# A change to a kernel

A Trainium2 kernel in Tile. Each change is traced through the code before it is run; then its result is given, and at the end why.

## The inputs

From the reference program:

~~~python
D_MODEL = 1024
BATCH = 1
SEQ = 128
DEPTH = 2
DEC_BATCH = 1
DEC_SEQ = 512
PAST_LEN = 128
GRID_W = 64
N_MIXERS = 2
N_CONV_LAYERS = (DEPTH + 1) // 2
N_SSD_LAYERS = DEPTH // 2
CONV_WIDTH = 2 * D_MODEL
CONV_K = 31
SSD_INNER = 2 * D_MODEL
SSD_HEAD_DIM = 64
SSD_HEADS = SSD_INNER // SSD_HEAD_DIM
SSD_GROUPS = 4
D_STATE = 128
SSD_CONV_K = 5
CHUNK = 128
XBC_DIM = SSD_INNER + 2 * SSD_GROUPS * D_STATE
SSD_PROJ_DIM = SSD_INNER + XBC_DIM + 2 * SSD_HEADS
EPS = 1e-6
kernel_name = 'conv_ssd_hybrid_diffusion_step'
_drawn_inputs = setup_inputs
def setup_inputs(seed: int = 0) -> dict:
    key = jax.random.key(seed)
    ks = jax.random.split(key, 32)
    f32 = jnp.float32
    nc, ns = N_CONV_LAYERS, N_SSD_LAYERS
    def nrm(k, shape, s):
        return jax.random.normal(k, shape, f32) * s
    def dt_bias(k):
        dt = jnp.exp(jax.random.uniform(k, (ns, SSD_HEADS), f32, math.log(1e-3), math.log(1e-1)))
        return dt + jnp.log(-jnp.expm1(-dt))
    state_shape = (DEC_BATCH, ns, SSD_HEADS, SSD_HEAD_DIM, D_STATE)
    return {
        'x_prompt': nrm(ks[0], (BATCH, SEQ, D_MODEL), 1.0),
        'x_sample': nrm(ks[1], (DEC_BATCH, DEC_SEQ, D_MODEL), 1.0),
        'state_fwd': nrm(ks[2], state_shape, 0.5),
        'state_bwd': nrm(ks[3], state_shape, 0.5),
        'c': nrm(ks[4], (DEC_BATCH, D_MODEL), 1.0),
        'c_ctx': nrm(ks[5], (D_MODEL,), 1.0),
        'ada_w': nrm(ks[6], (DEPTH, D_MODEL, 3 * D_MODEL), 0.5 * D_MODEL ** -0.5),
        'ada_b': nrm(ks[7], (DEPTH, 3 * D_MODEL), 0.02),
        'norm_g': 1.0 + nrm(ks[8], (DEPTH, D_MODEL), 0.1),
        'conv_w_in': nrm(ks[9], (nc, D_MODEL, 3 * CONV_WIDTH), D_MODEL ** -0.5),
        'conv_b_in': nrm(ks[10], (nc, 3 * CONV_WIDTH), 0.02),
        'conv_w_dw': nrm(ks[11], (nc, CONV_K, CONV_WIDTH), CONV_K ** -0.5),
        'conv_b_dw': nrm(ks[12], (nc, CONV_WIDTH), 0.02),
        'conv_ln_g': 1.0 + nrm(ks[13], (nc, CONV_WIDTH), 0.1),
        'conv_ln_b': nrm(ks[14], (nc, CONV_WIDTH), 0.02),
        'conv_w_out': nrm(ks[15], (nc, CONV_WIDTH, D_MODEL), CONV_WIDTH ** -0.5),
        'ssd_w_in': nrm(ks[16], (ns, D_MODEL, SSD_PROJ_DIM), D_MODEL ** -0.5),
        'ssd_w_conv': nrm(ks[17], (ns, SSD_CONV_K, XBC_DIM), SSD_CONV_K ** -0.5),
        'ssd_b_conv': nrm(ks[18], (ns, XBC_DIM), 0.02),
        'ssd_dt_bias_f': dt_bias(ks[19]),
        'ssd_dt_bias_b': dt_bias(ks[20]),
        'ssd_a_log_f': jnp.log(jax.random.uniform(ks[21], (ns, SSD_HEADS), f32, 1.0, 16.0)),
        'ssd_a_log_b': jnp.log(jax.random.uniform(ks[22], (ns, SSD_HEADS), f32, 1.0, 16.0)),
        'ssd_d': 1.0 + nrm(ks[23], (ns, SSD_HEADS), 0.1),
        'ssd_norm_g': 1.0 + nrm(ks[24], (ns, SSD_INNER), 0.1),
        'ssd_w_out': nrm(ks[25], (ns, SSD_INNER, D_MODEL), SSD_INNER ** -0.5),
        'final_norm_g': 1.0 + nrm(ks[26], (D_MODEL,), 0.1),
    }
def setup_inputs(seed=0):
    import zlib
    import numpy as np
    out = dict(_drawn_inputs(seed))
    spreads = {}
    factors = {'conv_b_in': 8.0, 'conv_b_dw': 6.715, 'conv_ln_b': 8.0, 'ssd_d': 5.682}
    for name, (base, spread) in spreads.items():
        noise = np.random.default_rng([zlib.crc32(name.encode()), seed]).standard_normal(out[name].shape)
        drawn = base * np.exp(spread * noise) if base else spread * noise
        out[name] = jnp.asarray(drawn.astype(out[name].dtype))
    for name, factor in factors.items():
        out[name] = (out[name] * factor).astype(out[name].dtype)
    return out
~~~

## The kernel

This version passes the check below. Parts that the changes do not touch are left out, as marked.

~~~python
from contextlib import ExitStack
import concourse.bass as bass
import concourse.tile as tile
from concourse import mybir
from concourse._compat import with_exitstack
F32 = mybir.dt.float32
F32R = mybir.dt.float32r
I32 = mybir.dt.int32
AF = mybir.ActivationFunctionType
ALU = mybir.AluOpType
P = 128
NT = 640
NP = 128
HN = 320
KD = 8
EPS = 1e-6
CK = 31
NH = 32
NG = 4
PW = 642
_C = {}
_n = 0
for _name, _w in (
    ("ng0", 8), ("ng1", 8), ("fg", 8), ("ada_b", 48), ("cond", 16), ("w_c", 24 * 5), ("b_c", 24),
    ("sn_g", 16), ("dtb", 1), ("alog", 1), ("sel", 2), ("eye", 128), ("d", 32),
):
    _C[_name] = (_n, _n + _w)
    _n += _w
NCST = _n
# ... lines 30 to 34 left out
def trunk(ctx: ExitStack, tc: tile.TileContext, a: dict):
    nc = tc.nc
    PSUM = bass.MemoryType.PSUM
    gp = ctx.enter_context(tc.tile_pool(name="gp", bufs=1))
    dr = ctx.enter_context(tc.tile_pool(name="dr", bufs=1, space=bass.MemoryType.DRAM))
    V, S, G, T = nc.vector, nc.scalar, nc.gpsimd, nc.tensor
    cst = gp.tile([P, NCST], F32, name="cst")
    nc.sync.dma_start(out=cst, in_=a["cst"][:, 0:NCST])
    cst0 = []
    def c(name, i=0, n=1):
        o = _C[name][0] + i
        if o >= NCST:
            return cst0[0][:, o - NCST : o - NCST + n]
        return cst[:, o : o + n]
    eye = c("eye", 0, 128)
    ones = gp.tile([P, P], F32, name="ones")
    V.memset(ones, 1.0)
    junk = gp.tile([P, 1], F32, name="junk1")
    epsb = gp.tile([P, 1], F32, name="epsb")
    V.memset(epsb, EPS)
    x = []
    for k in range(KD):
        x.append(gp.tile([P, NT], F32, name=f"x{k}"))
    def split_w(src, n, sub, pool=gp, bufs=(2, 3, 3)):
        wf = pool.tile([P, 1024], F32, tag="wf", bufs=bufs[0], name="wf")
        nc.sync.dma_start(out=wf[:, :n], in_=src)
        wh = pool.tile([P, 1024], F32R, tag="wh", bufs=bufs[1], name="wh")
        S.copy(out=wh[:, :n], in_=wf[:, :n])
        wl = pool.tile([P, 1024], F32R, tag="wl", bufs=bufs[2], name="wl")
        sub.tensor_sub(out=wl[:, :n], in0=wf[:, :n], in1=wh[:, :n].bitcast(F32))
        return wh, wl
    ap_ctx = ctx.enter_context(ExitStack())
    ap = ap_ctx.enter_context(tc.tile_pool(name="ap", bufs=1))
    scz = ap.tile([P, KD, 32], F32, name="scz")
    V.memset(scz, 0.0)
    S.activation(out=scz[:, :, 0:2], in_=c("cond", 0, 16).rearrange("p (k c) -> p k c", c=2), func=AF.Silu)
    S.activation(out=junk, in_=scz[:, 0, 0:1], func=AF.Sqrt, scale=0.0, bias=epsb)
    mod = [gp.tile([P, 12, 2, 2], F32, name=f"mod{l}") for l in range(2)]
    def shift(l, k, cd):
        return mod[l][:, k, 0, cd : cd + 1]
    def gain(l, m, cd):
        return mod[l][:, 8 + m // 2, m % 2, cd : cd + 1]
    def ada_load(l, b, wtile, nk):
        ws = []
        for k0 in range(0, KD, nk):
            w = wtile("wa")
            nc.sync.dma_start(out=w[:, 0 : nk * 256], in_=a["w_ada"][12 * l + b, :, k0 * 256 : (k0 + nk) * 256])
            ws += [w[:, k * 256 : k * 256 + 256] for k in range(nk)]
        return l, b, ws
    def ada_products(ws, ps):
        for k, w in enumerate(ws):
            q = k % 4 * 32
            T.matmul(ps[q : q + 32, 0:256], lhsT=scz[:, k, :], rhs=w, start=k < 4, stop=k >= 4)
        row = ap.tile([P, 256], F32, tag="ada_row", bufs=2, name="ada_row")
        S.copy(out=row, in_=ps[:, 0:256])
        return row
    def ada_turn(row, ps):
        for j in range(2):
            T.matmul(ps[:, 2 * j : 2 * j + 2], lhsT=row[:, j * 128 : j * 128 + 128], rhs=c("sel", 0, 2), start=True, stop=True)
    def ada_bias(l, b, ps, act=False):
        if act:
            for j in range(2):
                S.activation(out=mod[l][:, b, j], in_=ps[:, 2 * j : 2 * j + 2], func=AF.Identity, bias=c("ada_b", 24 * l + 2 * b + j))
        else:
            V.tensor_tensor(out=mod[l][:, b], in0=ps.rearrange("p (j c) -> p j c", c=2), in1=c("ada_b", 24 * l + 2 * b, 2).unsqueeze(2).broadcast_to([P, 2, 2]), op=ALU.add)
    def ada_block(l, b, ws, ps):
        ada_turn(ada_products(ws, ps), ps[:, 256:260])
        ada_bias(l, b, ps[:, 256:260])
    gsc = [gp.tile([P, KD, 2], F32, name=f"gsc{l}") for l in range(2)]
    def ada_scale(l, k):
        S.activation(out=gsc[l][:, k, :], in_=mod[l][:, k, 1], func=AF.Identity, scale=c(f"ng{l}", k), bias=c(f"ng{l}", k))
    EVEN = ((0, HN, 0), (HN, NT, 0))
    ODD = ((0, 384, 0), (384, NT, 128))
    def dense(ps, wh, wl, wcol, hi, lo, first, last, banks=EVEN):
        ws, wls = wh[:, wcol : wcol + 128], wl[:, wcol : wcol + 128]
        for n, (w, h) in enumerate(((ws, hi), (wls, hi), (ws, lo))):
            for b, (t0, t1, at) in enumerate(banks):
                T.matmul(ps[:, b, at : at + t1 - t0], lhsT=w, rhs=h[:, t0:t1], start=first and n == 0, stop=last and n == 2)
    def dense_all(ps, wh, wl, tiles, wofs, banks=EVEN):
        nk = len(tiles)
        for b, (t0, t1, at) in enumerate(banks):
            for k, (hi, lo) in enumerate(tiles):
                ws, wls = wh[:, wofs[k] : wofs[k] + 128], wl[:, wofs[k] : wofs[k] + 128]
                for n, (w, t) in enumerate(((ws, hi), (ws, lo), (wls, hi))):
                    T.matmul(ps[:, b, at : at + t1 - t0], lhsT=w, rhs=t[:, t0:t1], start=k == 0 and n == 0, stop=k == nk - 1 and n == 2)
    SEGS = ((0, slice(0, 64)), (1, slice(64, HN)))
    def halves(t):
        return t.rearrange("p (b n) -> p b n", b=2)
    def gated_residual(l, m, ps):
        for cd, sl in SEGS:
            xv = halves(x[m])[:, :, sl]
            V.scalar_tensor_tensor(out=xv, in0=ps[:, :, sl], scalar=gain(l, m, cd), in1=xv, op0=ALU.mult, op1=ALU.add)
    FIVE = tuple((ch * 128, 128) for ch in range(5))
    def column_sums(ps, tiles, parts=FIVE):
        for i, (t0, nt) in enumerate(parts):
            for n, t in enumerate(tiles):
                last = T.matmul(ps[0:nt, i : i + 1], lhsT=t[:, t0 : t0 + nt], rhs=ones[:, 0:1], start=n == 0, stop=n == len(tiles) - 1)
        return last
    def spread(ps, col, parts=FIVE):
        for i, (t0, nt) in enumerate(parts):
            last = T.matmul(ps[:, t0 : t0 + nt], lhsT=col[0:nt, i : i + 1].broadcast_to([nt, P]), rhs=eye[0:nt, 0:nt], start=True, stop=True)
        return ps[:, 0 : parts[-1][0] + parts[-1][1]], last
    QN = 160
    def quarter_sums(ps, t, first, last):
        for q in range(4):
            T.matmul(ps[q * 32 : q * 32 + 32, :], lhsT=ones[:, 0:32], rhs=t[:, q * QN : q * QN + QN], start=first, stop=last)
    def quarter_rstd(ps, n, rqt):
        r = rqt("rq")
        S.activation(out=r, in_=ps, func=AF.Sqrt, scale=1.0 / n, bias=epsb)
        V.reciprocal(out=r, in_=r)
        return r
    def quarter_spread(ps, r):
        for q in range(4):
            T.matmul(ps[:, q // 2, q % 2 * QN : q % 2 * QN + QN], lhsT=eye[:, 32 * q : 32 * q + 1].broadcast_to([P, P]), rhs=r, start=True, stop=True)
        return ps[:, :, 0:HN]
    def hbuf(name, dt=F32R):
        return gp.tile([P, NT], dt, tag="hT", bufs=16, name=name)
    def modulate(l, k, t, o, sub=V, act=False):
        hi, lo = hbuf("h_hi"), hbuf("h_lo")
        for cd, sl in SEGS:
# ... lines 155 to 162 left out
        sub.tensor_sub(out=lo, in0=o, in1=hi.bitcast(F32))
        return hi, lo
    def keep_order(begun):
        prev = {}
        for ins in nc.cur_bb.bb.instructions[begun:]:
            e = str(ins.engine)
            if e in prev:
                tc.add_manual_dep(ins, prev[e], mybir.DependencyInfo(mybir.DependencyClass.NoSync, mybir.DependencyReason.DATA), reason="order")
            prev[e] = ins.name
    first = {}
    h = []
    pa_ctx = ExitStack()
    pp = ctx.enter_context(tc.tile_pool(name="l0ps", bufs=1, space=PSUM))
    def mm(name):
        return pp.tile([P, 2, 512], F32, tag="mm", bufs=2, name=name)
    tm_ctx = ctx.enter_context(ExitStack())
    tmp = tm_ctx.enter_context(tc.tile_pool(name="tm", bufs=1))
    cst0.append(tmp.tile([P, NCST0], F32, name="cst0"))
    px_ctx = ExitStack()
    px = px_ctx.enter_context(tc.tile_pool(name="xps", bufs=1, space=PSUM))
    with tc.tile_pool(name="sp", bufs=1) as sp, tc.tile_pool(name="sps", bufs=1, space=PSUM) as sps:
        def stt(name):
            return sp.tile([P, NT], F32, tag="st", bufs=11, name=name)
        def wat(name):
            return sp.tile([P, 1024], F32, tag="wa", bufs=12, name=name)
        def ada(k):
            ada_block(*ada_load(0, k, wat, 4), sps.tile([P, 512], F32, tag="ada", bufs=2, name="ada"))
            ada_scale(0, k)
        def product(k, xr):
            h.append(modulate(0, k, xr[k], stt("modo"), V, k % 2 == 1))
            for (g, ps), (wh, wl) in zip(first, wfirst):
                dense(ps, wh, wl, k * 128, *h[k], k == 0, k == 7)
        for k in range(KD):
            nc.sync.dma_start(out=x[k], in_=a["x"][:, k, :])
        rps = px.tile([P, 2, 512], F32, tag="x", bufs=1, name="rps")
        with tc.high_priority(offset=1000):
# ... lines 199 to 202 left out
            pr0 = quarter_spread(rps, quarter_rstd(rps[:, 0, 320:480], 1024, lambda name: sp.tile([P, QN], F32, name=name)))
            rs0 = stt("rs0")
            S.copy(out=halves(rs0), in_=pr0)
        S.activation(out=junk, in_=rs0[:, 0:1], func=AF.Sigmoid)
# ... lines 207 to 210 left out
        first = [(16, mm("u16_")), (0, mm("u0_")), (17, px.tile([P, 2, 512], F32, tag="x", bufs=1, name="u17_"))]
        nc.sync.dma_start(out=cst0[0], in_=a["cst"][:, NCST : NCST + NCST0])
        xr = []
# ... lines 214 to 219 left out
    with tc.tile_pool(name="l0", bufs=1) as lp:
        def cs(name, dt=F32):
            return lp.tile([P, NT], dt, tag="cs", bufs=32, name=name)
        ssum = lp.tile([P, 2, QN], F32, name="ssum")
        LAG = 10
        Z_AT = {5: (0,), 10: (1,), 13: (2,), 14: (3, 4), 15: (5, 6)}
        Z_END = list(range(7, 16))
# ... lines 227 to 230 left out
        def z_more(n):
            for _ in range(min(n, len(Z_END))):
                z_tile(Z_END.pop(0))
        ahead = []
        def in_tile(mt):
            while len(ahead) < 2 and order:
                m = order.pop(0)
                ahead.append((m, split_w(a["w_in1"][m], 1024, G)))
            m, (wh, wl) = ahead.pop(0)
            assert m == mt
            ps = mm(f"u{mt}_")
            dense_all(ps, wh, wl, h, [k * 128 for k in range(KD)])
            return ps
        cv = [None] * 16
        eb = []
        for i in range(3):
            t = lp.tile([P, 2, 30], F32, name=f"eb{i}")
            G.memset(t, 0.0)
            eb.append(t)
        def sigmoid(i, psg):
            sg = tmp.tile([P, NT], F32, tag="tm", bufs=2, name="sg")
            S.activation(out=halves(sg), in_=psg[:, :, 0:HN], func=AF.Sigmoid, bias=c("b_in", 16 + i))
            return sg
        def gate(i, sg, psa):
            v = tmp.tile([P, NT], F32, tag="v", bufs=4, name="v")
            V.scalar_tensor_tensor(out=halves(v), in0=psa[:, :, 0:HN], scalar=c("b_in", i), in1=halves(sg), op0=ALU.add, op1=ALU.mult)
            return i, v
        def w_dw(i, tap):
            return c("w_dw", i * CK + tap)
        def rows(t):
            return t.rearrange("p (r w) -> p r w", w=64)
        def conv(items, npool, final=False):
            order = sorted((t for t in range(CK) if t != 15), key=lambda t: -abs(t - 15))
            late, taps = order[:npool], order[npool:]
            accs = [cvp.tile([P, 1024], F32, tag="cva", bufs=2, name="cva")[:, 0:NT] for _ in items]
# ... lines 266 to 274 left out
            for (i, v), acc in zip(items, accs):
# ... lines 276 to 285 left out
                pr = lp.tile([P, 2, 15, 15], F32, tag="pr", bufs=1, name="seam")
# ... lines 287 to 292 left out
                for tap in late:
                    d = tap - 15
                    lo, hi = max(0, -d), min(64, 64 - d)
                    tp = lp.tile([P, 10, 52], F32, tag="tp", bufs=3, name="tp")
# ... lines 297 to 306 left out
        def ln_sums(i, ps):
            sq = tmp.tile([P, NT], F32, tag="tm", bufs=2, name="sq")
            S.activation(out=sq, in_=cv[i], func=AF.Square)
            for t, s in ((cv[i], 0), (sq, QN)):
                quarter_sums(ps[:, s : s + QN], t, True, True)
            if i:
                V.tensor_add(out=ssum, in0=ssum, in1=ps[:, 0 : 2 * QN].rearrange("p (a n) -> p a n", a=2))
            else:
                V.tensor_copy(out=ssum, in_=ps[:, 0 : 2 * QN].rearrange("p (a n) -> p a n", a=2))
        sz = [None] * 16
        def side(i):
            ps = mm("side")
            row = None
            if loaded:
                l, b, ws = loaded.pop(0)
                row = ada_products(ws, ps[:, 0, :])
            if i >= 0:
                ln_sums(i, ps[:, 1, :])
            if late:
                loaded.append(ada_load(*late.pop(0), cst_w, 2))
            return row and (l, b, row)
        def turned(sd, ps):
            if sd:
                l, b, row = sd
                ada_turn(row, ps[:, 0, HN : HN + 4])
                return lambda: ada_bias(l, b, ps[:, 0, HN : HN + 4])
            return lambda: None
        def gated(i):
            psg = in_tile(16 + i)
            sg = sigmoid(i, psg)
            sd = side(i - 6)
            psa = in_tile(i)
            bias = turned(sd, psa)
            item = gate(i, sg, psa)
            bias()
            return item
        def z_tile(j):
            ps = in_tile(32 + j)
            sz[j] = cs(f"sz{j}")
            S.activation(out=halves(sz[j]), in_=ps[:, :, 0:HN], func=AF.Silu, bias=c("b_in", 32 + j))
        def cst_w(name):
            return cs(name)
# ... lines 349 to 352 left out
        cvp = pa_ctx.enter_context(tc.tile_pool(name="cvps", bufs=1, space=PSUM))
# ... lines 354 to 371 left out
        def w_out1(depth):
            while len(wahead) < depth and worder:
                wahead.append(split_w(*worder.pop(0), G if len(worder) > 21 else V))
        def w_next():
            w_out1(2)
            return wahead.pop(0)
        z_more(1)
        pst = cvp.tile([P, 1024], F32, tag="cva", bufs=2, name="pst").rearrange("p (a n) -> p a n", a=2)
        for i in range(LAG, 16):
            sq = tmp.tile([P, NT], F32, tag="tm", bufs=2, name="sq")
# ... lines 382 to 387 left out
        mr = lp.tile([P, 2, QN], F32, name="mr")
        todo = []
        def then(ins):
            if todo:
                tc.add_manual_dep(ins.ins, todo[-1].ins.name, mybir.DependencyInfo(mybir.DependencyClass.NoSync, mybir.DependencyReason.DATA), reason="order")
            todo.append(ins)
        with tc.high_priority(offset=1000):
# ... lines 395 to 397 left out
            msq = lp.tile([P, QN], F32, name="msq")
# ... lines 399 to 403 left out
            mu = tmp.tile([P, NT], F32, tag="tm", bufs=2, name="mu")
            rl = tmp.tile([P, NT], F32, tag="tm", bufs=2, name="rl")
            pmr = [cvp.tile([P, 1024], F32, tag="cva", bufs=2, name="pmr").rearrange("p (b n) -> p b n", b=2) for _ in range(2)]
# ... lines 407 to 412 left out
        def normalise(i):
            t = cvp.tile([P, 1024], F32, tag="cva", bufs=2, name="cn")[:, 0:NT]
            then(V.tensor_sub(out=t, in0=cv[i], in1=mu))
            then(V.tensor_mul(out=t, in0=t, in1=rl))
            S.activation(out=t, in_=t, func=AF.Silu, scale=c("ln_g", i), bias=c("ln_b", i))
            scaled.append(t)
        def gate_z(i):
            then(V.tensor_mul(out=sz[i], in0=scaled[i], in1=sz[i]))
            hi = cs("y_hi", F32R) if i < 9 else hbuf("y_hi")
            S.copy(out=hi, in_=sz[i])
            lo = cs("y_lo", F32R)
            G.tensor_sub(out=lo, in0=sz[i], in1=hi.bitcast(F32))
            yh.append(hi)
            yl.append(lo)
        for i in range(17):
# ... lines 428 to 433 left out
            if i:
                gate_z(i - 1)
        S.activation(out=junk, in_=yh[15][:, 0:1].bitcast(F32), func=AF.Sqrt, scale=0.0, bias=epsb)
        def mo(name):
            return cvp.tile([P, 1024], F32, tag="cva", bufs=2, name=name).rearrange("p (b n) -> p b n", b=2)
        for k in range(KD):
            ada_scale(1, k)
        sqs = []
        for pi, (m0, nm) in enumerate(((0, 3), (3, 3), (6, 2))):
            if pi != 1:
                loaded += [ada_load(1, 8 + pi + b, cst_w if pi else lambda name: hbuf(name, F32), 2) for b in range(2)]
            pss = [(mm if pi == 0 and j < 2 or pi and j else mo)(f"o{m0 + j}_") for j in range(nm)]
            for kp in range(8):
                wh, wl = w_next()
# ... lines 448 to 451 left out
            for j in range(nm):
# ... lines 453 to 460 left out
                else:
                    sqs.append(sq)
        wfirst = [split_w(a["w_dt"], 1024, V), split_w(a["w_xbc"][0], 1024, V)]
        pgs = []
        def gates(n):
            for _ in range(n):
                if not pgs or len(pgs[-1][1]) == 2:
                    pgs.append((mo("ada"), []))
                l, b, ws = loaded.pop(0)
                pgs[-1][1].append((l, b, ada_products(ws, pgs[-1][0][:, len(pgs[-1][1]), :])))
        rps = mm("rps")
        gates(2)
        quarter_sums(rps[:, 0, HN : HN + QN], acc, True, False)
        for n, sq in enumerate(sqs):
            quarter_sums(rps[:, 0, HN : HN + QN], sq, False, n == 1)
        gates(2)
        rs1 = quarter_spread(rps, quarter_rstd(rps[:, 0, HN : HN + QN], 1024, lambda name: lp.tile([P, QN], F32, name=name)))
        for ps, blocks in pgs:
            for n, (l, b, row) in enumerate(blocks):
                ada_turn(row, ps[:, n, 256:260])
                ada_bias(l, b, ps[:, n, 256:260])
        first = [mm("dt"), mm("xs")]
        h = []
        xr = []
        for k in range(KD):
            xr.append(cs("xr"))
            V.tensor_mul(out=halves(xr[k]), in0=halves(x[k]), in1=rs1)
            h.append(modulate(1, k, xr[k], cs("modo"), V, k % 2 == 1))
            for ps, (wh, wl) in zip(first, wfirst):
                dense(ps, wh, wl, k * 128, *h[k], k == 0, k == 7, ODD)
    tm_ctx.close()
    ap_ctx.close()
    l1_ctx = ctx.enter_context(ExitStack())
    lp = l1_ctx.enter_context(tc.tile_pool(name="l1", bufs=1))
    if True:
        def t2k(name):
            return lp.tile([P, 656], F32, tag="xs", bufs=3, name=name)
        def tnt(name):
            return t2k(name)[:, 0:NT]
        def in_tile(name, src):
            ps = mm(name)
            wh, wl = split_w(src, 1024, V)
            dense_all(ps, wh, wl, h, [k * 128 for k in range(KD)], ODD)
            return ps
        up = []
        for i in range(2):
            t = lp.tile([P, 646], F32, name=f"up{i}")
# ... lines 508 to 512 left out
        def evacuate(ps):
            u = up[nup[0] % 2]
            nup[0] += 1
            S.copy(out=u[:, 2:130], in_=ps[:, 0, 0:NP])
            S.copy(out=halves(u[:, 132:644]), in_=ps[:, :, 128:384])
            return u
        msk = lp.tile([P, P], I32, name="msk")
        nc.sync.dma_start(out=msk, in_=a["msk"])
        colt = [lp.tile([P, 5, P], F32, name=f"cols{n}") for n in (1, 2)]
        cols1, cols2 = ([t[:, ch, :] for ch in range(5)] for t in colt)
        decb = lp.tile([P, P, 3], F32, name="decb")
        acd = dr.tile([P, 384], F32, name="acd")
        decd = dr.tile([P, 3], F32, name="decd")
        def at(back, ch, h):
            return 64 * back + 32 * (ch // 3) + h, ch % 3 * 128
        def tr(name):
            return lp.tile([P, NT], F32, tag="yhl", bufs=8, name=name)[:, 0:384]
        def chunks(t):
            return t.rearrange("p (c l) -> p c l", l=128)
        xr, rp, e, q, t, u, v, one = (tr(n) for n in ("xr", "rp", "e", "q", "t", "u", "v", "one"))
        G.memset(xr, 0.0)
        G.memset(one, 1.0)
        G.memset(chunks(one)[0:64, :, 0:1], 0.0)
        G.memset(chunks(one)[64:128, :, 127:128], 0.0)
        an = lp.tile([P, 1], F32, name="an")
        S.activation(out=an, in_=c("alog"), func=AF.Exp)
        pdt = first[0]
        for r in (0, 64):
            S.activation(out=xr[r : r + 32, :], in_=pdt[r : r + 32, 0, 0:384], func=AF.Identity, bias=c("dtb")[r : r + 32, :])
            V.tensor_scalar(out=xr[r + 32 : r + 64, 0:256], in0=pdt[r + 32 : r + 64, 1, 128:384], scalar1=c("dtb")[r + 32 : r + 64, :], scalar2=None, op0=ALU.add)
        first[1] = evacuate(first[1])
        pa_ctx.close()
        pq = ctx.enter_context(tc.tile_pool(name="l1ps", bufs=1, space=PSUM))
        V.scalar_tensor_tensor(out=e, in0=xr, scalar=-1.0, in1=xr, op0=ALU.mult, op1=ALU.min)
        S.activation(out=e, in_=e, func=AF.Exp)
        V.tensor_scalar(out=rp, in0=xr, scalar1=0.0, scalar2=None, op0=ALU.max)
        S.activation(out=v, in_=rp, func=AF.Exp, scale=-1.0)
        V.tensor_scalar(out=q, in0=e, scalar1=2.0, scalar2=None, op0=ALU.add)
        V.reciprocal(out=q, in_=q)
        V.tensor_mul(out=t, in0=e, in1=q)
        V.tensor_mul(out=t, in0=t, in1=t)
        V.tensor_scalar(out=u, in0=t, scalar1=1.0 / 17, scalar2=None, op0=ALU.mult)
        for n in (15, 13, 11, 9, 7, 5, 3):
            V.scalar_tensor_tensor(out=u, in0=u, scalar=1.0 / n, in1=t, op0=ALU.add, op1=ALU.mult)
        V.tensor_scalar(out=u, in0=u, scalar1=1.0, scalar2=2.0, op0=ALU.add, op1=ALU.mult)
        V.tensor_mul(out=q, in0=q, in1=u)
        V.tensor_mul(out=v, in0=v, in1=q)
        V.tensor_add(out=v, in0=v, in1=rp)
        S.activation(out=v, in_=v, func=AF.Ln)
        V.tensor_mul(out=e, in0=e, in1=q)
        V.tensor_add(out=e, in0=e, in1=rp)
        V.tensor_scalar(out=q, in0=e, scalar1=an, scalar2=-1.0, op0=ALU.mult, op1=ALU.mult)
        ac = rp
        V.tensor_tensor_scan(out=ac[0:64, :], data0=one[0:64, :], data1=q[0:64, :], initial=0.0, op0=ALU.mult, op1=ALU.add)
        V.tensor_tensor_scan(out=ac[64:128, ::-1], data0=one[64:128, ::-1], data1=q[64:128, ::-1], initial=0.0, op0=ALU.mult, op1=ALU.add)
        nc.sync.dma_start(out=acd, in_=ac)
        V.tensor_sub(out=chunks(t)[0:64], in0=chunks(ac)[0:64, :, 127:128].broadcast_to([64, 3, 128]), in1=chunks(ac)[0:64])
        V.tensor_sub(out=chunks(t)[64:128], in0=chunks(ac)[64:128, :, 0:1].broadcast_to([64, 3, 128]), in1=chunks(ac)[64:128])
        V.scalar_tensor_tensor(out=v, in0=xr, scalar=0.0, in1=v, op0=ALU.min, op1=ALU.add)
        V.tensor_sub(out=v, in0=ac, in1=v)
        ea = u
        S.activation(out=ea, in_=ac, func=AF.Exp)
        S.activation(out=t, in_=t, func=AF.Exp)
        V.tensor_mul(out=t, in0=t, in1=e)
        de = lp.tile([P, 3], F32, name="de")
        V.tensor_copy(out=de[0:64, :], in_=chunks(ea)[0:64, :, 127])
        V.tensor_copy(out=de[64:128, :], in_=chunks(ea)[64:128, :, 0])
        nc.sync.dma_start(out=decd, in_=de)
        nc.sync.dma_start(out=decb, in_=decd.unsqueeze(0).broadcast_to([P, P, 3]))
        for n, z in enumerate((v, ea, t, e)):
            pt = pq.tile([P, 512], F32, tag="b", bufs=3, name="pt")
            for ch in range(3):
                T.transpose(pt[:, ch * 128 : ch * 128 + 128], z[:, ch * 128 : ch * 128 + 128], eye)
            pv = pt[:, 0:384].rearrange("p (c d b h) -> p c d b h", c=3, d=2, b=2)
            cv_ = colt[n // 2][:, :, 64 * (n % 2) : 64 * (n % 2) + 64].rearrange("p c (d h) -> p c d h", d=2)
            S.copy(out=cv_[:, 0:3], in_=pv[:, :, :, 0, :])
            V.tensor_copy(out=cv_[:, 3:5], in_=pv[:, 0:2, :, 1, :])
        def xbc(name, j, tag, bufs):
            u = evacuate(in_tile(name, a["w_xbc"][j])) if j else first.pop()
            acc = lp.tile([P, PW], F32, tag=tag, bufs=bufs, name=name)
            S.activation(out=acc, in_=u[:, 0:PW], func=AF.Identity, scale=c("w_c", j * 5), bias=c("b_c", j))
            for d in range(1, 5):
                V.scalar_tensor_tensor(out=acc, in0=u[:, d : d + PW], scalar=c("w_c", j * 5 + d), in1=acc, op0=ALU.mult, op1=ALU.add)
            silu[name] = S.activation(out=acc, in_=acc, func=AF.Silu)
            return acc
        silu = {}
        def cofs(ch):
            return 0 if ch == 0 else 2 + ch * 128
        D8 = lambda ap: ap.rearrange("p (h q) -> p h q", h=8)
        def bc64(cols, o):
            return cols[:, o : o + 8].unsqueeze(2).broadcast_to([P, 8, 64])
        grp = {}
        def to_tokens(src, dst):
            for c0, c1 in ((1, 5), (0, 1)):
                pt = pq.tile([P, 512], F32, tag="tr", bufs=1, name="ptx")
                for ch in range(c0, c1):
                    T.transpose(pt[:, (ch - c0) * 128 : (ch - c0) * 128 + 128], src[:, cofs(ch) : cofs(ch) + 128], eye)
                S.copy(out=dst[:, c0:c1, :], in_=pt[:, 0 : (c1 - c0) * 128].rearrange("p (c n) -> p c n", n=128))
        def phase_x(g):
            xt = lp.tile([P, 5, 512], F32, tag="xt", bufs=2, name="xt")
            grp[g] = dict(xt=[xt[:, ch, :] for ch in range(5)])
            for j in range(4):
                xs = xbc("xs", 4 * g + j, "xs", 3)
                to_tokens(xs, xt[:, :, j * 128 : j * 128 + 128])
                yield
        def phase_bc(g):
            B = xbc("B", 16 + g, "bc", 2)
            Bt = lp.tile([P, 5, 128], F32, tag="Bt", bufs=1, name="Bt")
            to_tokens(B, Bt)
            yield
            C = xbc("C", 20 + g, "bc", 2)
            grp[g].update(B=B, Bt=Bt, C=C, silu=silu["C"])
            yield
        last_spread = {}
        def phase_z(g):
            zt = grp[g]["zt"] = lp.tile([P, 4, NT], F32, tag="zs", bufs=1, name="zs")
            for j in range(4):
                with ExitStack() as hold:
                    if g and j == 2:
                        hold.enter_context(tc.issue_after(last_spread[g - 1].ins))
                    ps = in_tile("pz", a["w_z"][4 * g + j])
                zh = halves(zt[:, j])
                S.activation(out=zh[:, :, 64:HN], in_=ps[:, :, 128:384], func=AF.Silu)
                S.activation(out=zh[:, :, 0:64], in_=ps[:, 0, 0:NP].rearrange("p (b n) -> p b n", b=2), func=AF.Silu)
                yield
        def phase_b(g):
# ... lines 639 to 641 left out
            for st, key, c0 in ((sf, "st_f", 1), (sb, "st_b", 4)):
                st[c0] = lp.tile([P, 512], F32, tag="st", bufs=6, name=f"{key}{c0}")
                nc.sync.dma_start(out=st[c0], in_=a[key][g])
            def chunk_state(ch, back):
                xw = lp.tile([P, 512], F32, tag="xw", bufs=2, name="xw")
                G.tensor_mul(out=D8(xw), in0=D8(xt[ch]), in1=bc64(cols2[ch], 32 * back + o8))
                ps = pq.tile([P, 512], F32, tag="b", bufs=3, name="pst")
                T.matmul(ps, lhsT=Bt[:, ch, :], rhs=xw, start=True, stop=True)
                return ps
            def chain(step, back):
                st = sb if back else sf
                ch = 4 - step if back else 1 + step
                nx = ch - 1 if back else ch + 1
                ps = chunk_state(ch, back)
                st[nx] = lp.tile([P, 512], F32, tag="st", bufs=6, name="stn")
                r, col = at(back, ch, o8)
                dec = decb[:, r : r + 8, col // 128].unsqueeze(2).broadcast_to([P, 8, 64])
                G.tensor_mul(out=D8(st[nx]), in0=D8(st[ch]), in1=dec)
                V.tensor_add(out=st[nx], in0=st[nx], in1=ps)
            def spare(name):
                return pq.tile([P, 512], F32, tag="b", bufs=3, name=name) if g < 3 else pq.tile([P, 512], F32, tag="tr", bufs=1, name=name)
            def final_prompt(back):
                ps = chunk_state(0, back)
                o = lp.tile([P, 512], F32, tag="st", bufs=6, name="stp")
                S.copy(out=o, in_=ps)
                nc.sync.dma_start(out=a["o_st"][back, g], in_=o)
            def decays(ch):
                gfs = []
                for hq in range(2):
                    gf = lp.tile([P, 512], F32, tag="gf", bufs=5, name="gf").rearrange("p (h n) -> p h n", h=4)
                    gb = lp.tile([P, 512], F32, tag="gf", bufs=5, name="gb").rearrange("p (h n) -> p h n", h=4)
                    for back, gt in enumerate((gf, gb)):
                        o = 32 * back + o8 + 4 * hq
                        r, col = at(back, ch, o8 + 4 * hq)
                        nc.sync.dma_start(out=gt, in_=acd[r : r + 4, col : col + 128].unsqueeze(0).broadcast_to([P, 4, 128]))
                        G.tensor_sub(out=gt, in0=gt, in1=cols1[ch][:, o : o + 4].unsqueeze(2).broadcast_to([P, 4, 128]))
                    V.copy_predicated(out=gf, mask=msk.unsqueeze(1).broadcast_to([P, 4, 128]), data=gb)
                    with ExitStack() as hold:
                        if True:
                            hold.enter_context(tc.issue_after(grp[g]["silu"].ins))
                        S.activation(out=gf, in_=gf, func=AF.Exp)
                    gfs.append(gf)
                return gfs
            def chunk_y(ch, gfs):
                l0 = cofs(ch)
                pcb = pq.tile([P, 512], F32, tag="b", bufs=3, name="pcb")
                T.matmul(pcb[:, 0:128], lhsT=B[:, l0 : l0 + 128], rhs=C[:, l0 : l0 + 128], start=True, stop=True)
                for gf in gfs:
                    V.tensor_mul(out=gf, in0=gf, in1=pcb[:, 0:128].unsqueeze(1).broadcast_to([P, 4, 128]))
                cbd = lp.tile([P, 1], F32, tag="cbd", bufs=2, name="cbd")
                V.scalar_tensor_tensor(out=pcb[:, 128:256], in0=pcb[:, 0:128], scalar=1.0, in1=eye, op0=ALU.mult, op1=ALU.mult, accum_out=cbd)
                co = lp.tile([P, 8], F32, tag="co", bufs=2, name="co")
                V.scalar_tensor_tensor(out=co, in0=cols2[ch][:, 96 + o8 : 104 + o8], scalar=cbd, in1=c("d", o8, 8), op0=ALU.mult, op1=ALU.add)
                y = lp.tile([P, 512], F32, tag="y", bufs=2, name="y")
                G.tensor_mul(out=D8(y), in0=D8(xt[ch]), in1=co.unsqueeze(2).broadcast_to([P, 8, 64]))
                if ch:
                    for st, o in ((sf, 64 + o8), (sb, 96 + o8)):
                        po = pq.tile([P, 512], F32, tag="b", bufs=3, name="po")
                        T.matmul(po, lhsT=C[:, l0 : l0 + 128], rhs=st[ch], start=True, stop=True)
                        yo = lp.tile([P, 512], F32, tag="yo", bufs=2, name="yo")
                        V.tensor_mul(out=D8(yo), in0=D8(po), in1=bc64(cols1[ch], o))
                        G.tensor_add(out=y, in0=y, in1=yo)
                py = pq.tile([P, 512], F32, tag="b", bufs=3, name="py")
# ... lines 705 to 707 left out
                yt = lp.tile([P, 512], F32, tag="yo", bufs=2, name="yt")
                S.copy(out=yt, in_=py)
                pt = spare("pty")
                for j in range(4):
                    T.transpose(pt[:, j * 128 : j * 128 + 128], y[:, j * 128 : j * 128 + 128], eye)
                V.tensor_add(out=yt, in0=yt, in1=pt)
                zt = grp[g]["zt"]
                if ch:
# ... lines 716 to 729 left out
            for j in range(4):
                for lst in (yh, yl):
                    lst.append(lp.tile([P, NT], F32R, tag="yhl", bufs=8, name="yhl") if g < 3 else hbuf("yhl"))
            def normalised(sides):
# ... lines 734 to 736 left out
                for j in range(4):
                    sqs = []
                    for b in sides:
                        sqs.append(lp.tile([P, 512], F32, tag="xw", bufs=2, name="ysq"))
# ... lines 741 to 745 left out
                r = lp.tile([P, QN], F32, tag="rq", bufs=1, name="rq")[rows]
                S.activation(out=r, in_=sums[rows], func=AF.Sqrt, scale=1.0 / 512, bias=epsb[rows])
                V.reciprocal(out=r, in_=r)
                for b in sides:
                    for q in (2 * b, 2 * b + 1):
                        last_spread[g] = T.matmul(ps[b][:, q % 2 * QN : q % 2 * QN + QN], lhsT=eye[rows, 32 * q : 32 * q + 1].broadcast_to([rows.stop - rows.start, P]), rhs=r, start=True, stop=True)
                for j in range(4):
                    t = zt[:, j]
                    for b in sides:
                        sl = slice(b * HN, b * HN + HN)
                        V.scalar_tensor_tensor(out=t[:, sl], in0=t[:, sl], scalar=c("sn_g", 4 * g + j), in1=ps[b][:, 0:HN], op0=ALU.mult, op1=ALU.mult)
                    S.copy(out=yh[j][:, tok], in_=t[:, tok])
                    V.tensor_sub(out=yl[j][:, tok], in0=t[:, tok], in1=yh[j][:, tok].bitcast(F32))
                    yield
            order = (4, 3, 2, 1, 0) if g < 3 else (4, 3, 0, 2, 1)
            gfs = decays(order[0])
            for n, ch in enumerate(order):
                if n < 3:
                    chain(n, 1)
# ... lines 765 to 774 left out
        def out2(g):
            yh, yl = grp[g]["yh"], grp[g]["yl"]
            for mp in range(4):
                wh, wl = split_w(a["w_out2"][g, mp], 1024, G)
                for j in range(2):
                    ps = mm("o2")
                    dense_all(ps, wh, wl, list(zip(yh, yl)), [k * 256 + j * 128 for k in range(4)])
                    gated_residual(1, 2 * mp + j, ps)
                yield
        AHEAD = 1000
        PRE = True
        def rest(*gens):
            for g in gens:
                for _ in g:
                    pass
        rest(phase_x(0))
        for g in range(NG):
            rest(phase_bc(g))
            rest(phase_z(g))
            if g:
                rest(out2(g - 1))
            with tc.high_priority(offset=AHEAD):
                rest(phase_b(g))
            if g < 3:
                rest(phase_x(g + 1))
        yh, yl = grp[3]["yh"], grp[3]["yl"]
        w = {}
        for mp in range(4):
            if mp < 3:
                wh, wl = split_w(a["w_out2"][3, mp], 1024, V)
                for k in range(4):
                    w[k, mp] = wh[:, k * 256 : k * 256 + 256], wl[:, k * 256 : k * 256 + 256]
                continue
            wf = gp.tile([P, 1024], F32, tag="wf", bufs=2, name="wf")
            nc.sync.dma_start(out=wf, in_=a["w_out2"][3, mp])
            for kp in range(2):
                wh, wl = hbuf("wh3")[:, 0:512], hbuf("wl3")[:, 0:512]
                S.copy(out=wh, in_=wf[:, kp * 512 : kp * 512 + 512])
                V.tensor_sub(out=wl, in0=wf[:, kp * 512 : kp * 512 + 512], in1=wh.bitcast(F32))
                for k in range(2):
                    w[2 * kp + k, mp] = wh[:, k * 256 : k * 256 + 256], wl[:, k * 256 : k * 256 + 256]
        parts = ((0, 128), (128, 128), (256, 64))
        for b in (1, 0):
            tok = slice(b * HN, b * HN + HN)
            acc = lp.tile([P, HN], F32, tag="xs", bufs=3, name="acc")
            for m in range(KD):
                ps = mm("o2")[:, 0, 0:HN]
                for k in range(4):
                    wh, wl = (z[:, m % 2 * 128 : m % 2 * 128 + 128] for z in w[k, m // 2])
                    for n, (wt, t) in enumerate(((wh, yh[k]), (wh, yl[k]), (wl, yh[k]))):
                        T.matmul(ps, lhsT=wt, rhs=t[:, tok], start=k == 0 and n == 0, stop=k == 3 and n == 2)
                for cd, sl in SEGS:
                    xv = x[m][:, tok][:, sl]
                    V.scalar_tensor_tensor(out=xv, in0=ps[:, sl], scalar=gain(1, m, cd), in1=xv, op0=ALU.mult, op1=ALU.add)
                if m == 0:
                    S.activation(out=acc, in_=x[m][:, tok], func=AF.Square)
                else:
                    sq = lp.tile([P, HN], F32, tag="xs", bufs=3, name="sq")
# ... lines 833 to 835 left out
            ps = pq.tile([P, 512], F32, tag="b", bufs=3, name="rps")
            column_sums(ps[:, 384:387], [acc, sq], parts)
            rc = gp.tile([P, 5], F32, tag="rc", bufs=1, name="rc")
            for p, cols in ((P, slice(0, 2)), (64, slice(2, 3))):
                S.activation(out=rc[0:p, cols], in_=ps[0:p, 384:387][:, cols], func=AF.Sqrt, scale=1.0 / 1024, bias=epsb[0:p])
                V.reciprocal(out=rc[0:p, cols], in_=rc[0:p, cols])
            rs, _ = spread(ps, rc, parts)
            for k in range(KD):
                o = lp.tile([P, 512], F32, tag="st", bufs=6, name="fo")[:, 0:HN]
                V.scalar_tensor_tensor(out=o, in0=x[k][:, tok], scalar=c("fg", k), in1=rs, op0=ALU.mult, op1=ALU.mult)
                nc.sync.dma_start(out=a["o_y"][:, k, tok], in_=o)
def layout(inp):
    import numpy as np
# ... lines 849 to 857 left out
    wo = f["conv_w_out"][0].reshape(8, 2, P, 1024)
    for i, (m0, nm) in enumerate(((0, 3), (3, 3), (6, 2))):
        z[f"w_out1_{i}"] = con(wo[:, :, :, m0 * 128 : (m0 + nm) * 128].transpose(0, 2, 1, 3)).reshape(8, P, 2 * nm * 128)
    wi = f["ssd_w_in"][0]
    z["w_xbc"] = con(wi[:, 2048:5120].reshape(KD, P, 24, 128).transpose(2, 1, 0, 3)).reshape(24, P, 1024)
    z["w_z"] = con(wi[:, 0:2048].reshape(KD, P, 16, 128).transpose(2, 1, 0, 3)).reshape(16, P, 1024)
    def rows4(v):
        return np.concatenate([v[0:32], v[0:32], v[32:64], v[32:64]])
# ... lines 866 to 871 left out
    def put(name, arr):
        lo, hi = _C[name]
        cs[: arr.shape[0], lo:hi] = arr
    def cols(v):
        return v.reshape(-1, P).T
# ... lines 877 to 900 left out
OUTS = {"o_y": (P, KD, NT), "o_st": (2, NG, P, 512)}
def unlayout(o_y, o_st):
    import numpy as np
    y = np.ascontiguousarray(o_y.transpose(2, 1, 0)).reshape(2, HN, 1024)
    st = np.ascontiguousarray(o_st.reshape(2, NG, P, 8, 64).transpose(0, 1, 3, 4, 2)).reshape(2, 1, 1, NH, 64, 128)
    return (
        np.ascontiguousarray(y[:, :64]).reshape(1, NP, 1024),
        np.ascontiguousarray(y[:, 64:]).reshape(1, NT - NP, 1024),
        st[0],
        st[1],
    )
def kernel(**inputs):
# ... lines 913 to 917 left out
    for n, v in arrays.items():
        aps[n] = nc.dram_tensor(n, v.shape, mybir.dt.from_np(v.dtype), kind="ExternalInput").ap()
    for n, s in OUTS.items():
        aps[n] = nc.dram_tensor(n, s, F32, kind="ExternalOutput").ap()
# ... lines 922 to 926 left out
~~~

## The check

Each version is built for the chip and then run in the instruction-level simulator with its race detector on. The run must end, and the outputs must be finite and agree with the reference within bounds. A version can fail by a data race, a semaphore race, a deadlock, NaN or inf, wrong values, a read of memory that it has not written, or a refusal by the build. The simulator fills memory that was never written with NaN and refuses most reads of bytes that still belong to an earlier tile. Tile gives a tile its slot at its first write; tiles of one tag take their slots in the order in which the code first writes them, while other ready work may be reordered; a deadlock over slots is found when the kernel is built.

## Change 1, to the kernel above

~~~diff
--- before.py
+++ after.py
@@ -13,6 +13,7 @@
 NP = 128
 HN = 320
 KD = 8
+WB, GF = (2, 2, 3), 7
 EPS = 1e-6
 CK = 31
 NH = 32
@@ -55,7 +56,10 @@
     x = []
     for k in range(KD):
         x.append(gp.tile([P, NT], F32, name=f"x{k}"))
-    def split_w(src, n, sub, pool=gp, bufs=(2, 3, 3)):
+    wp_ctx = ctx.enter_context(ExitStack())
+    wp = [wp_ctx.enter_context(tc.tile_pool(name="wp", bufs=1)), (2, 3, 3)]
+    def split_w(src, n, sub, pool=None, bufs=None):
+        pool, bufs = pool or wp[0], bufs or wp[1]
         wf = pool.tile([P, 1024], F32, tag="wf", bufs=bufs[0], name="wf")
         nc.sync.dma_start(out=wf[:, :n], in_=src)
         wh = pool.tile([P, 1024], F32R, tag="wh", bufs=bufs[1], name="wh")
@@ -490,8 +494,10 @@
                 dense(ps, wh, wl, k * 128, *h[k], k == 0, k == 7, ODD)
     tm_ctx.close()
     ap_ctx.close()
+    wp_ctx.close()
     l1_ctx = ctx.enter_context(ExitStack())
     lp = l1_ctx.enter_context(tc.tile_pool(name="l1", bufs=1))
+    wp[:] = lp, WB
     if True:
         def t2k(name):
             return lp.tile([P, 656], F32, tag="xs", bufs=3, name=name)
@@ -534,59 +540,61 @@
         G.memset(one, 1.0)
         G.memset(chunks(one)[0:64, :, 0:1], 0.0)
         G.memset(chunks(one)[64:128, :, 127:128], 0.0)
-        an = lp.tile([P, 1], F32, name="an")
-        S.activation(out=an, in_=c("alog"), func=AF.Exp)
-        pdt = first[0]
-        for r in (0, 64):
-            S.activation(out=xr[r : r + 32, :], in_=pdt[r : r + 32, 0, 0:384], func=AF.Identity, bias=c("dtb")[r : r + 32, :])
-            V.tensor_scalar(out=xr[r + 32 : r + 64, 0:256], in0=pdt[r + 32 : r + 64, 1, 128:384], scalar1=c("dtb")[r + 32 : r + 64, :], scalar2=None, op0=ALU.add)
+        with tc.high_priority(offset=1000):
+            an = lp.tile([P, 1], F32, name="an")
+            S.activation(out=an, in_=c("alog"), func=AF.Exp)
+            pdt = first[0]
+            for r in (0, 64):
+                S.activation(out=xr[r : r + 32, :], in_=pdt[r : r + 32, 0, 0:384], func=AF.Identity, bias=c("dtb")[r : r + 32, :])
+                V.tensor_scalar(out=xr[r + 32 : r + 64, 0:256], in0=pdt[r + 32 : r + 64, 1, 128:384], scalar1=c("dtb")[r + 32 : r + 64, :], scalar2=None, op0=ALU.add)
         first[1] = evacuate(first[1])
         pa_ctx.close()
         pq = ctx.enter_context(tc.tile_pool(name="l1ps", bufs=1, space=PSUM))
-        V.scalar_tensor_tensor(out=e, in0=xr, scalar=-1.0, in1=xr, op0=ALU.mult, op1=ALU.min)
-        S.activation(out=e, in_=e, func=AF.Exp)
-        V.tensor_scalar(out=rp, in0=xr, scalar1=0.0, scalar2=None, op0=ALU.max)
-        S.activation(out=v, in_=rp, func=AF.Exp, scale=-1.0)
-        V.tensor_scalar(out=q, in0=e, scalar1=2.0, scalar2=None, op0=ALU.add)
-        V.reciprocal(out=q, in_=q)
-        V.tensor_mul(out=t, in0=e, in1=q)
-        V.tensor_mul(out=t, in0=t, in1=t)
-        V.tensor_scalar(out=u, in0=t, scalar1=1.0 / 17, scalar2=None, op0=ALU.mult)
-        for n in (15, 13, 11, 9, 7, 5, 3):
-            V.scalar_tensor_tensor(out=u, in0=u, scalar=1.0 / n, in1=t, op0=ALU.add, op1=ALU.mult)
-        V.tensor_scalar(out=u, in0=u, scalar1=1.0, scalar2=2.0, op0=ALU.add, op1=ALU.mult)
-        V.tensor_mul(out=q, in0=q, in1=u)
-        V.tensor_mul(out=v, in0=v, in1=q)
-        V.tensor_add(out=v, in0=v, in1=rp)
-        S.activation(out=v, in_=v, func=AF.Ln)
-        V.tensor_mul(out=e, in0=e, in1=q)
-        V.tensor_add(out=e, in0=e, in1=rp)
-        V.tensor_scalar(out=q, in0=e, scalar1=an, scalar2=-1.0, op0=ALU.mult, op1=ALU.mult)
-        ac = rp
-        V.tensor_tensor_scan(out=ac[0:64, :], data0=one[0:64, :], data1=q[0:64, :], initial=0.0, op0=ALU.mult, op1=ALU.add)
-        V.tensor_tensor_scan(out=ac[64:128, ::-1], data0=one[64:128, ::-1], data1=q[64:128, ::-1], initial=0.0, op0=ALU.mult, op1=ALU.add)
-        nc.sync.dma_start(out=acd, in_=ac)
-        V.tensor_sub(out=chunks(t)[0:64], in0=chunks(ac)[0:64, :, 127:128].broadcast_to([64, 3, 128]), in1=chunks(ac)[0:64])
-        V.tensor_sub(out=chunks(t)[64:128], in0=chunks(ac)[64:128, :, 0:1].broadcast_to([64, 3, 128]), in1=chunks(ac)[64:128])
-        V.scalar_tensor_tensor(out=v, in0=xr, scalar=0.0, in1=v, op0=ALU.min, op1=ALU.add)
-        V.tensor_sub(out=v, in0=ac, in1=v)
-        ea = u
-        S.activation(out=ea, in_=ac, func=AF.Exp)
-        S.activation(out=t, in_=t, func=AF.Exp)
-        V.tensor_mul(out=t, in0=t, in1=e)
-        de = lp.tile([P, 3], F32, name="de")
-        V.tensor_copy(out=de[0:64, :], in_=chunks(ea)[0:64, :, 127])
-        V.tensor_copy(out=de[64:128, :], in_=chunks(ea)[64:128, :, 0])
-        nc.sync.dma_start(out=decd, in_=de)
-        nc.sync.dma_start(out=decb, in_=decd.unsqueeze(0).broadcast_to([P, P, 3]))
-        for n, z in enumerate((v, ea, t, e)):
-            pt = pq.tile([P, 512], F32, tag="b", bufs=3, name="pt")
-            for ch in range(3):
-                T.transpose(pt[:, ch * 128 : ch * 128 + 128], z[:, ch * 128 : ch * 128 + 128], eye)
-            pv = pt[:, 0:384].rearrange("p (c d b h) -> p c d b h", c=3, d=2, b=2)
-            cv_ = colt[n // 2][:, :, 64 * (n % 2) : 64 * (n % 2) + 64].rearrange("p c (d h) -> p c d h", d=2)
-            S.copy(out=cv_[:, 0:3], in_=pv[:, :, :, 0, :])
-            V.tensor_copy(out=cv_[:, 3:5], in_=pv[:, 0:2, :, 1, :])
+        with tc.high_priority(offset=1000):
+            V.scalar_tensor_tensor(out=e, in0=xr, scalar=-1.0, in1=xr, op0=ALU.mult, op1=ALU.min)
+            S.activation(out=e, in_=e, func=AF.Exp)
+            V.tensor_scalar(out=rp, in0=xr, scalar1=0.0, scalar2=None, op0=ALU.max)
+            S.activation(out=v, in_=rp, func=AF.Exp, scale=-1.0)
+            V.tensor_scalar(out=q, in0=e, scalar1=2.0, scalar2=None, op0=ALU.add)
+            V.reciprocal(out=q, in_=q)
+            V.tensor_mul(out=t, in0=e, in1=q)
+            V.tensor_mul(out=t, in0=t, in1=t)
+            V.tensor_scalar(out=u, in0=t, scalar1=1.0 / 17, scalar2=None, op0=ALU.mult)
+            for n in (15, 13, 11, 9, 7, 5, 3):
+                V.scalar_tensor_tensor(out=u, in0=u, scalar=1.0 / n, in1=t, op0=ALU.add, op1=ALU.mult)
+            V.tensor_scalar(out=u, in0=u, scalar1=1.0, scalar2=2.0, op0=ALU.add, op1=ALU.mult)
+            V.tensor_mul(out=q, in0=q, in1=u)
+            V.tensor_mul(out=v, in0=v, in1=q)
+            V.tensor_add(out=v, in0=v, in1=rp)
+            S.activation(out=v, in_=v, func=AF.Ln)
+            V.tensor_mul(out=e, in0=e, in1=q)
+            V.tensor_add(out=e, in0=e, in1=rp)
+            V.tensor_scalar(out=q, in0=e, scalar1=an, scalar2=-1.0, op0=ALU.mult, op1=ALU.mult)
+            ac = rp
+            V.tensor_tensor_scan(out=ac[0:64, :], data0=one[0:64, :], data1=q[0:64, :], initial=0.0, op0=ALU.mult, op1=ALU.add)
+            V.tensor_tensor_scan(out=ac[64:128, ::-1], data0=one[64:128, ::-1], data1=q[64:128, ::-1], initial=0.0, op0=ALU.mult, op1=ALU.add)
+            nc.sync.dma_start(out=acd, in_=ac)
+            V.tensor_sub(out=chunks(t)[0:64], in0=chunks(ac)[0:64, :, 127:128].broadcast_to([64, 3, 128]), in1=chunks(ac)[0:64])
+            V.tensor_sub(out=chunks(t)[64:128], in0=chunks(ac)[64:128, :, 0:1].broadcast_to([64, 3, 128]), in1=chunks(ac)[64:128])
+            V.scalar_tensor_tensor(out=v, in0=xr, scalar=0.0, in1=v, op0=ALU.min, op1=ALU.add)
+            V.tensor_sub(out=v, in0=ac, in1=v)
+            ea = u
+            S.activation(out=ea, in_=ac, func=AF.Exp)
+            S.activation(out=t, in_=t, func=AF.Exp)
+            V.tensor_mul(out=t, in0=t, in1=e)
+            de = lp.tile([P, 3], F32, name="de")
+            V.tensor_copy(out=de[0:64, :], in_=chunks(ea)[0:64, :, 127])
+            V.tensor_copy(out=de[64:128, :], in_=chunks(ea)[64:128, :, 0])
+            nc.sync.dma_start(out=decd, in_=de)
+            nc.sync.dma_start(out=decb, in_=decd.unsqueeze(0).broadcast_to([P, P, 3]))
+            for n, z in enumerate((v, ea, t, e)):
+                pt = pq.tile([P, 512], F32, tag="b", bufs=3, name="pt")
+                for ch in range(3):
+                    T.transpose(pt[:, ch * 128 : ch * 128 + 128], z[:, ch * 128 : ch * 128 + 128], eye)
+                pv = pt[:, 0:384].rearrange("p (c d b h) -> p c d b h", c=3, d=2, b=2)
+                cv_ = colt[n // 2][:, :, 64 * (n % 2) : 64 * (n % 2) + 64].rearrange("p c (d h) -> p c d h", d=2)
+                S.copy(out=cv_[:, 0:3], in_=pv[:, :, :, 0, :])
+                V.tensor_copy(out=cv_[:, 3:5], in_=pv[:, 0:2, :, 1, :])
         def xbc(name, j, tag, bufs):
             u = evacuate(in_tile(name, a["w_xbc"][j])) if j else first.pop()
             acc = lp.tile([P, PW], F32, tag=tag, bufs=bufs, name=name)
@@ -668,8 +676,8 @@
             def decays(ch):
                 gfs = []
                 for hq in range(2):
-                    gf = lp.tile([P, 512], F32, tag="gf", bufs=5, name="gf").rearrange("p (h n) -> p h n", h=4)
-                    gb = lp.tile([P, 512], F32, tag="gf", bufs=5, name="gb").rearrange("p (h n) -> p h n", h=4)
+                    gf = lp.tile([P, 512], F32, tag="gf", bufs=GF, name="gf").rearrange("p (h n) -> p h n", h=4)
+                    gb = lp.tile([P, 512], F32, tag="gf", bufs=GF, name="gb").rearrange("p (h n) -> p h n", h=4)
                     for back, gt in enumerate((gf, gb)):
                         o = 32 * back + o8 + 4 * hq
                         r, col = at(back, ch, o8 + 4 * hq)
@@ -800,12 +808,12 @@
         yh, yl = grp[3]["yh"], grp[3]["yl"]
         w = {}
         for mp in range(4):
-            if mp < 3:
+            if mp < 2:
                 wh, wl = split_w(a["w_out2"][3, mp], 1024, V)
                 for k in range(4):
                     w[k, mp] = wh[:, k * 256 : k * 256 + 256], wl[:, k * 256 : k * 256 + 256]
                 continue
-            wf = gp.tile([P, 1024], F32, tag="wf", bufs=2, name="wf")
+            wf = lp.tile([P, 1024], F32, tag="wf", bufs=wp[1][0], name="wf")
             nc.sync.dma_start(out=wf, in_=a["w_out2"][3, mp])
             for kp in range(2):
                 wh, wl = hbuf("wh3")[:, 0:512], hbuf("wl3")[:, 0:512]
~~~

### Trace

1. The diff, hunk by hunk.
   - Module level: `WB, GF = (2, 2, 3), 7` are new names.
   - `split_w`: a new SBUF pool `wp` is opened after the `x` tiles. The tags `wf`, `wh`, `wl` move from `gp` to `wp[0]`, with counts `wp[1]`, at first (2, 3, 3).
   - End of layer 0: `wp_ctx.close()`, then `wp[:] = lp, WB`, so layer 1 splits its weights in `lp` with 2, 2, 3 slots.
   - The dt chain: two `tc.high_priority(offset=1000)` blocks, one up to the reads of `pdt`, one from the first op on `e` to the `colt` copies. `evacuate(first[1])`, `pa_ctx.close()` and the opening of `pq` stay between them.
   - `decays`: tag `gf` goes from 5 to 7 slots.
   - Tail: `mp < 3` becomes `mp < 2`. mp 2 now also goes through `hbuf`, and `wf` there comes from `lp`.

2. Are the names bound before use? `wp` is a list of a pool and a tuple, and `split_w` reads it at the call. `pool or wp[0]` gives the `wp` pool in layer 0. After `wp[:] = lp, WB` it gives `lp`, which the line above has bound. The first layer 1 call is inside `in_tile`, later in the code. The tail's `bufs=wp[1][0]` is 2, the count that `split_w` gives the same tag in the same pool, so the tag keeps one count and one shape, [P, 1024] F32.

3. Do the pools close in stack order? SBUF pools open as `gp`, `wp`, `ap`, `tm`, then `sp` (a `with`, ended), then `l0` (a `with`, ended before the closes). The closes are `tm_ctx`, `ap_ctx`, `wp_ctx`: innermost first. `gp` stays open and still takes tiles such as `hT`, as it does across the opening of `ap`.

4. Is any tile of `wp` used after its close? The last layer 0 splits are `wfirst = [split_w(a["w_dt"]...), split_w(a["w_xbc"][0]...)]`. They are read by `dense(ps, wh, wl, k * 128, ...)` for k = 0..7 inside the `l0` block. Layer 1 redefines `in_tile` to call `split_w` itself. `first` carries PSUM tiles only. Nothing printed holds a weight across the close, and tiles of `lp` that fall on the old bytes wait for the releases.

5. Space per partition. Before: 2 + 3 + 3 = 8 slots of 4096 bytes, 32768 bytes in `gp` throughout. Layer 0 now: `wp` with the same 32768. Layer 1 now: 2 + 2 + 3 = 7 slots, 28672 bytes, plus two more `gf` slots of 512 × 4 = 2048 bytes, 4096. That sums to 32768, so growth is zero in both phases. PSUM counts are unchanged.

6. Does `wh` with 2 slots stall for ever in layer 1? `in_tile` writes one wh, then `dense_all` reads it: one live. `out2` splits once per mp and uses it for j = 0, 1 before the next: one live. In phase_z, j = 2 with g > 0 holds TensorE instructions behind `last_spread[g - 1].ins`. That matmul comes from phase_b(g-1), earlier in the code, and none of its inputs comes from a later `wh`. The wait therefore points backwards and no cycle closes.

7. The tail and `wh`/`wl`: mp 0 and mp 1 stay live through both passes of `for b in (1, 0)`. That is 2 of 2 wh slots and 2 of 3 wl slots. A third wh would never get a slot, but `mp < 2` stops at two. The previous wh tiles are from out2(2), whose matmuls come earlier.

8. The tail and `hT`, 16 slots. For g = 3, `hbuf("yhl")` gives 4 × 2 = 8 tiles, live to the end. mp 2: kp 0 and 1, each wh3 and wl3, is 4 tiles; mp 3 is 4 more. The total is 8 + 8 = 16, exactly the tag. The 16 tiles of layer 1's `h` must be free by then. Their last readers are the four `in_tile("pz", ...)` of phase_z(3), which precede phase_b(3), and phase_x(g + 1) runs only for g < 3. No printed line asks for an `hbuf` after the tail loop. It fits with none to spare.

9. Does mp 2 fill the right entries? `wf` holds w_out2[3, 2], 1024 columns. kp 0 copies columns 0..511 into `hbuf(...)[:, 0:512]` of 640, and k = 0, 1 give w[0, 2] and w[1, 2], 256 columns each. kp 1 gives w[2, 2] and w[3, 2] from columns 512..1023. That is the column map of the `split_w` branch, k * 256. The lookup `w[k, m // 2]` at m = 4, 5 finds mp 2. High is a copy to F32R on ScalarE and low a subtraction of the bitcast on VectorE, both SBUF to SBUF. The two wf slots serve mp 0..3 in turn, each freed after its copies and subtractions.

10. The priority blocks. Could the chain run before its inputs? `G.memset(xr, 0.0)` and the `one` memsets remain outside at lower priority. Still, the activation into `xr[r : r + 32, :]` and the scans that read `one` have tracked dependencies on them. Columns 256:384 of the rows r+32..r+63 come from the memset only, as they did. Every statement in the chain keeps its text and relative order, so the values do not change.

11. Does priority disturb slots? The eight `yhl` tiles are first written in the chain or its memsets, and group 0's yhl tiles come later in code order, so they wait. The four `pt` tiles come first on tag `b` with 3 slots. Each is released by its `S.copy` and `V.tensor_copy`, also inside the block, so the fourth gets a slot. `pq` takes 3 + 1 banks where `cvps` had 2 × 2, and its first writes wait for those releases. `pdt` is read in its bank 0 by ScalarE and bank 1 by VectorE. For the shared bank of `pt`, Tile orders the two readers.

12. The DRAM round trip: `acd` and `decd` are tiles written by `dma_start` and read later by `dma_start`. The Trainium skill's DMA page says a dependent DMA needs a wait on the first one's completion semaphore, being on one queue is not enough. Both are pool tiles, so the read-after-write is tracked and that wait is emitted, whatever the priority.

13. `gf` with 7 slots: one `decays` call makes 4 tiles. Each gb frees after `copy_predicated`, two gf stay for `chunk_y`. Where the next call sits is in the left-out part of phase_b, but seven slots admit every arrangement that five did. The Exp held by `issue_after(grp[g]["silu"].ins)` follows an activation of phase_bc(g), earlier in code, and that one needs no gf.

14. Weighing: no fault was found. The riskiest new access is mp 2's weights in `hbuf`, which bring `hT` to 16 of 16. It closes on `bufs=16` with `h` last read in phase_z(3). The second is the narrower `wh`, closed by `if mp < 2`. The space sum is level at 32768 bytes. What remains open is the left-out lines and how the pools are placed. The forecast is a pass.

Verdict before the run: it passes the check (chance of passing: 88 in 100).

### Result

The version passed the check.

## Why change 1 passed

A near version deadlocked:

~~~text
DeadlockException: Deadlock detected!
Tile wh_10878 (needed by I-10879, InstTensorCopy from kernel.py::66) is waiting for a slot of tag 'wh' (without tag= or offset=, a tile's tag is its name) of pool 'l1' (bufs=2); all of that tag's slots are held by wh_10866, wh_10872.
If the tiles on a line above must be live at the same time, raise bufs= for their tag or give some of them another tag.
  line 930, in kernel: with tile.TileContext(nc, schedule_with_timeline_sim=True) as tc:
~~~

From that version to this one:

~~~diff
--- before.py
+++ after.py
@@ -809,5 +809,5 @@
         w = {}
         for mp in range(4):
-            if mp < 3:
+            if mp < 2:
                 wh, wl = split_w(a["w_out2"][3, mp], 1024, V)
                 for k in range(4):
~~~

The place most easily broken is the final `w_out2` loop. `WB` gives tag `wh` two slots in `lp`, and the tail keeps every weight tile in `w` through both passes of `for b in (1, 0)`. The `wh` tile of mp 0 is read last at m = 1 of the second pass. The first pass already needs mp 2's weights at m = 4. `if mp < 2` keeps exactly two `wh` tiles live; mp 2 and mp 3 take four `hbuf` tiles each. With the eight `hbuf("yhl")` tiles of group 3 that makes 16, the count of tag `hT`. The sixteen tiles of `h` are last read in `phase_z(3)`, before them.

The near version differs only in `if mp < 3`, so a third `split_w` runs in the tail. The message says `wh_10878` waits for a slot of tag `wh` in pool `l1` (bufs=2), with both slots held by `wh_10866` and `wh_10872`. Those are likely the tiles of mp 2, mp 0 and mp 1, and the blocked `InstTensorCopy` is `S.copy(out=wh[:, :n], in_=wf[:, :n])`, which the diff's hunk headers place at line 66. The slot rule comes from the message; the lifetimes come from the code. Tile found this deadlock while building, so no program reached a chip.

The trace in hindsight. The forecast was right. Step 7 decided it: two live `wh` tiles fill two slots, and a third "would never get a slot", which the near version's message bears out. Step 8 recounts correctly: 8 + 4 + 4 = 16 on tag `hT`. Step 5 also recounts: 7 × 4096 + 2 × 2048 = 32768 bytes. Step 13 rested partly on the left-out lines of `phase_b`. The pass settles the doubts left in step 14 about pool placement and the left-out lines, for the build and the simulator only.

To carry over. When a change cuts `bufs` for a tag shared by a streaming loop and by a tail that stores its tiles for several passes, count the tiles live together in the tail, and count again in the tag that receives the overflow.
